# Two layers: gated recurrence, sliding-window attention and memory attention with projections

A Trainium2 kernel in raw Bass, and a series of changes to it. Each change is traced through the code, then its result is given.

In `item_phase`, sync, ACT, DVE and PE run side by side over four memory heads and then eight main items, taken in pairs p = 0 and 1; three main pairs run in a `Fori` loop and the last pair is unrolled. Each item walks 2048 prompt positions in four chunks of 512, with a fifth pass for the eight sample rows. PE projects a branch and a gate from weights split into high and low float32r parts, ACT evacuates them, and DVE forms the gate product in `gz[c % 2]` and multiplies it by the attention or recurrence result, which sync stores to DRAM. Counting semaphores order the engines, with awaited values computed from i, p and c, and `Chain` makes an engine wait for its own instruction. `main_begin` holds the main items until `o_done` has counted all sixteen memory chunks and, in layer 0, until Pool's memsets are done.

## The inputs

The reference program's inputs, by name, type and shape:

~~~text
x_prompt: float32 [1, 2048, 1024]
x_sample: float32 [8, 1, 1024]
cache_mem_k: float32 [2, 8, 256, 4, 128]
cache_mem_v: float32 [2, 8, 256, 4, 128]
state_lru_h: float32 [1, 8, 1024]
state_conv: float32 [1, 8, 3, 1024]
cache_win_k: float32 [8, 128, 2, 64]
cache_win_v: float32 [8, 128, 2, 64]
mem_prompt: float32 [1, 256, 1024]
norm_g: float32 [2, 1024]
w_in: float32 [2, 1024, 3072]
w_out: float32 [2, 1536, 1024]
mem_norm_g: float32 [2, 1024]
w_mem_kv: float32 [2, 1024, 1024]
conv_w: float32 [1, 4, 1024]
conv_b: float32 [1, 1024]
lru_wa: float32 [1, 16, 64, 64]
lru_ba: float32 [1, 1024]
lru_wx: float32 [1, 16, 64, 64]
lru_bx: float32 [1, 1024]
lru_lambda: float32 [1, 1024]
kv_norm_g: float32 [1024]
w_kv: float32 [1024, 256]
sinks: float32 [1, 16]
final_g: float32 [1024]
~~~

## The kernel

This version passes the check below. Parts that the changes do not touch are left out, as marked.

~~~python
import numpy as np
import concourse.bass as bass
from concourse import mybir
from contextlib import ExitStack
F32 = mybir.dt.float32
F32R = mybir.dt.float32r
ALU = mybir.AluOpType
ACT = mybir.ActivationFunctionType
AX_X = mybir.AxisListType.X
D = 1024
KT = D // 128
T = 2048
TT = T // 128
NS = 8
TA = T + NS
CH = 512
NCH = T // CH
DIN = 3072
DMEM = 512
CAT = 1536
NI = CAT // 128
NMH = 4
M = 256
HD = 64
W = 128
NH = 16
EPS = 1e-6
NEG = -1e30
MEM_SCALE = 128 ** -0.5
R_CW, R_CB, R_BA, R_BX, R_LAM, R_G, R_KVG, R_MG, R_ST, R_H0, NR = 0, 4, 5, 6, 7, 8, 10, 11, 13, 37, 45
def ds(start, size):
    return slice(start, start + size) if isinstance(start, int) else bass.ds(start, size)
class Chain:
    def __init__(self, eng, sem, base=0):
        self.eng, self.sem, self.base, self.n = eng, sem, base, 0
    def link(self, ins):
        ins.then_inc(self.sem, 1)
        self.n += 1
        self.eng.wait_ge(self.sem, self.base + self.n)
class Mem:
    def __init__(self, nc, ctx):
        self.nc = nc
        base = 4224 + 32
        ctx.enter_context(nc.sbuf_tensor("fence", [128, (229344 - base) // 4], F32))
        self.HI = base
        self.WS = self.HI + KT * TA * 4
        self.LO = self.WS + 8 * KT * 128 * 4
        self.WK = self.LO + KT * TA * 4
        self.V0 = self.WK + 8192
        self.end = 229344
        f = self.WK
        names = [("ident", [128, 128]), ("prm", [128, KT, NR]), ("dvp", [128, KT, 4]), ("mask", [128, 3, 128]),
                 ("sink_bc", [128, NH]), ("sink_col", [128, 1]), ("eps", [128, 1]), ("stat", [128, 64]),
                 ("bs", [128, NI, NS]), ("gth_s", [128, NI, NS]), ("gh_s", [128, NI, NS]), ("zs", [128, NI, NS]),
                 ("out_t", [128, KT, 20]), ("knew", [128, 256]), ("hprev", [128, 1])]
        for name, shape in names:
            size = int(np.prod(shape[1:])) * 4
            self.__dict__[name] = self.at(name, shape, f)
            f += -(-size // 32) * 32
        self.gap = f + 768
        assert self.gap + 32 <= self.V0
        self.zs_hi = self.at("zs_hi", [128, NI, NS], f, F32R)
        self.zs_lo = self.at("zs_lo", [128, NI, NS], f + 384, F32R)
        assert f + 768 <= self.V0, f + 768 - self.V0
        self.hn = self.at("hn", [128, KT, TA], self.LO)
        self.hn_hi = self.at("hn_hi", [128, KT, TA], self.HI, F32R)
        self.hn_lo = self.at("hn_lo", [128, KT, TA], self.LO, F32R)
        s = KT * 128 * 4
        self.w_raw = [[self.at(f"w_raw{p}{b}", [128, KT, 128], self.WS + (p * 4 + b * 2) * s) for b in range(2)] for p in range(2)]
        self.w_lo = [[self.at(f"w_lo{p}{b}", [128, KT, 128], self.WS + (p * 4 + b * 2) * s, F32R) for b in range(2)] for p in range(2)]
        self.w_hi = [[self.at(f"w_hi{p}{b}", [128, KT, 128], self.WS + (p * 4 + b * 2 + 1) * s, F32R) for b in range(2)] for p in range(2)]
        self.wo_hi = self.at("wo_hi", [128, NI, D], self.HI, F32R)
        self.wo_lo = self.at("wo_lo", [128, NI, D], self.HI + NI * D * 4, F32R)
        assert self.HI + 2 * NI * D * 4 <= self.LO
        self.kT = self.at("kT", [128, (TT + 1) * 128], self.V0 + 8192)
        self.kV = self.at("kV", [128, TT + 1, 128], self.V0 + 8192 + (TT + 1) * 512)
        self.kv_end = self.V0 + 8192 + 2 * (TT + 1) * 512
        self.bank = [ctx.enter_context(nc.psum_tensor(f"bank{i}", [128, 512], F32)) for i in range(8)]
        self.z_d = nc.dram_tensor("z_scratch", (NI, 128, T), F32).ap()
        self.x1_d = nc.dram_tensor("x1_scratch", (TA, D), F32).ap()
        self.kmt_d = nc.dram_tensor("kmt_scratch", (2, 128, NMH * M), F32).ap()
    def at(self, name, shape, off, dt=F32):
        size = int(np.prod(shape[1:])) * 4
        assert off + size <= 229344, (name, off + size)
        return self.nc.alloc_sbuf_tensor_at(name, shape, dt, offset=off)
def bc(ap, n):
    return ap.unsqueeze(ap.ndim).broadcast_to(list(ap.shape) + [n])
def setup_phase(nc, m, sem, A):
    ld, ids, tr, ev = sem("su_ld"), sem("su_id"), sem("su_tr"), sem("su_ev")
    ch, ea, va = sem("su_ch"), sem("su_ea"), sem("su_va")
    rows = m.at("rows", [NR, D], m.V0)
# ... lines 92 to 98 left out
    with nc.Block() as block:
        @block.sync
        def _(sp_):
            for r, n, src in srcs:
                sp_.dma_start(rows[r:r + n, :], src).then_inc(ld, 16)
            sp_.dma_start(m.sink_bc[:, :], A["sinks"].broadcast_to([128, NH])).then_inc(ld, 16)
            for b in range(NS):
                sp_.dma_start(m.sink_col[b * NH:(b + 1) * NH, :], A["sinks"].rearrange("a h -> h a")).then_inc(ld, 16)
            sp_.wait_ge(ld, nld)
        @block.gpsimd
        def _(g):
            g.memset(m.ident[:, :], 0.0).then_inc(ids, 1)
            g.memset(m.mask[:, :, :], 0.0).then_inc(ids, 1)
            g.memset(m.eps[:, :], EPS).then_inc(ids, 1)
            g.wait_ge(ids, 3)
            g.affine_select(out=m.ident[:, :], in_=m.ident[:, :], compare_op=ALU.not_equal, fill=1.0,
                            base=0, pattern=[[-1, 128]], channel_multiplier=1).then_inc(ids, 1)
            g.memset(m.mask[:, 0, :], NEG).then_inc(ids, 1)
            g.affine_select(out=m.mask[:, 1, :], in_=m.mask[:, 1, :], compare_op=ALU.is_gt, fill=NEG,
                            base=0, pattern=[[1, 128]], channel_multiplier=-1).then_inc(ids, 1)
# ... lines 119 to 122 left out
        def _(pe):
            pe.wait_ge(ld, nld)
            pe.wait_ge(ids, 4)
            for k in range(KT):
                last = nc.tensor.transpose(ps[:, k, 0:NR], rows[:, k * 128:(k + 1) * 128], m.ident[0:NR, 0:NR])
            last.then_inc(tr, 1)
        @block.scalar
        def _(act):
            act.wait_ge(ea, 2)
            nc.scalar.activation(sp[:, 1, :], sp[:, 0, :], ACT.Exp).then_inc(va, 1)
# ... lines 133 to 157 left out
def memory_phase(nc, m, sem, A, outs):
# ... lines 159 to 173 left out
    with nc.Block() as block:
# ... lines 175 to 193 left out
        def _(act):
            act.wait_ge(ldx, 16)
            for t in range(2):
                nc.scalar.activation(junk[:, :], x[:, t, :], ACT.Square, accum_out=m.stat[:, t:t + 1]).then_inc(ss, 1)
                act.wait_ge(ss, t + 1)
            nc.scalar.activation(m.stat[:, 2:4], m.stat[:, 0:2], ACT.Sqrt, bias=m.eps[:, :], scale=1.0 / D).then_inc(ss, 1)
            for h in range(2):
                act.wait_ge(tr, h + 1)
# ... lines 202 to 206 left out
            for q in range(2 * KT):
                l = q // KT
                if q % KT == 0:
                    for k in range(KT):
                        if q and k == 0:
                            act.wait_ge(mmd, 4)
                        nc.scalar.activation(hh[:, k, :], hnm[:, k, :], ACT.Copy, scale=m.prm[:, k, R_MG + l:R_MG + l + 1]).then_inc(hhi, 1)
                act.wait_ge(ldw[q % 4], 16 * (q // 4 + 1))
                nc.scalar.activation(wh[:, l, q % KT, :], stage[q % 4][:, :], ACT.Copy).then_inc(whi, 1)
# ... lines 216 to 226 left out
            def evac(i):
                l, mt, h = i // 4, i // 2 % 2, i % 2
                v.wait_ge(mmd, i + 1)
                nc.vector.tensor_copy(kv[l][:, mt, h * 512:(h + 1) * 512], m.bank[4 + i % 2][:, :]).then_inc(kvr, 1)
# ... lines 231 to 276 left out
def input_norm_phase(nc, m, sem, A):
# ... lines 278 to 284 left out
    with nc.Block() as block:
        @block.sync
        def _(s):
            for t in range(TT + 1):
                if t >= 2:
                    s.wait_ge(x2, t - 1)
                n = rows(t)
                src = A["x_prompt"][0, t * 128:(t + 1) * 128, :] if t < TT else A["x_sample"].rearrange("b s d -> (b s) d")
                s.dma_start(x[t % 2][0:n, :], src).then_inc(ldx[t % 2], 16)
        @block.scalar
        def _(act):
            for t in range(TT + 2):
                if t <= TT:
# ... lines 298 to 302 left out
                    act.wait_ge(ss, 2 * t + 1)
                    nc.scalar.activation(st[0:n, 2 + p:3 + p], st[0:n, p:p + 1], ACT.Sqrt, bias=m.eps[0:n, :], scale=1.0 / D).then_inc(ss, 1)
                if t >= 1:
                    u, n = t - 1, rows(t - 1)
# ... lines 307 to 312 left out
        def _(v):
            c = Chain(v, ch)
            for t in range(TT + 1):
                n, p = rows(t), t % 2
                v.wait_ge(ss, 2 * t + 2)
                c.link(nc.vector.reciprocal(st[0:n, 4 + p:5 + p], st[0:n, 2 + p:3 + p]))
                nc.vector.tensor_scalar(y[p][0:n, :], x[p][0:n, :], st[0:n, 4 + p:5 + p], None, ALU.mult).then_inc(x2, 1)
# ... lines 320 to 330 left out
def split_phase(nc, m, sem, l):
    hi = sem(f"sp_hi{l}")
    with nc.Block() as block:
        @block.scalar
        def _(act):
            for k in range(KT):
                nc.scalar.activation(m.hn_hi[:, k, :], m.hn[:, k, :], ACT.Copy, scale=m.prm[:, k, R_G + l:R_G + l + 1]).then_inc(hi, 1)
        @block.vector
        def _(v):
            for k in range(KT):
                v.wait_ge(hi, k + 1)
                nc.vector.scalar_tensor_tensor(m.hn_lo[:, k, :], m.hn[:, k, :], m.prm[:, k, R_G + l:R_G + l + 1],
                                               m.hn_hi[:, k, :].bitcast(F32), ALU.mult, ALU.subtract)
def item_phase(nc, m, sem, l, A):
    P = f"it{l}_"
# ... lines 346 to 350 left out
    S = {n: sem(P + n) for n in names}
# ... lines 352 to 355 left out
    off = [V0]
    def buf(name, shape, dt=F32):
        t = m.at(P + name, shape, off[0], dt)
        off[0] += -(-int(np.prod(shape[1:])) * 4 // 32) * 32
        return t
# ... lines 361 to 378 left out
        qraw, qrot, cs, qf = buf("qraw", [128, CH]), buf("qrot", [128, CH]), buf("cs", [128, 2, CH]), buf("qf", [128, CH])
        p0 = off[0]
        Ps = buf("Ps", [128, 2, 4, 2 * W])
        PTs = buf("PTs", [128, 2, 2, CH])
        sk = buf("sk", [128, 2])
        qT = m.at(P + "qT", [128, CH], m.kv_end)
        vh = m.at(P + "vh", [128, 2, 128], m.kv_end + 2048)
        Pm, kmt = m.at(P + "Pm", [128, 4, M], p0), m.at(P + "kmt", [128, NMH, M], p0 + 4096)
        PTm, vm = m.at(P + "PTm", [128, 2, CH], p0 + 8192), m.at(P + "vm", [128, 2, DMEM], p0 + 12288)
    dv_i = m.at(P + "dv_i", [128, 4], m.gap)
    mx, negm, rs, rinv, es = (m.stat[:, 8 * i:8 * i + 8] for i in range(5))
    sden = m.stat[:, 40:48]
    w_in = A["w_in"][l].rearrange("(k p) n -> p k n", p=128)
    def cols(kind, j):
        if kind == "mem":
            return [[(2048 + 128 * j, 128, 0)], [(2560 + 128 * j, 128, 0)]]
        if l == 0:
            return [[(128 * j, 128, 0)], [(1024 + 128 * j, 128, 0)]]
        return [[(64 * j, 64, 0), (512 + 64 * j, 64, 64)], [(1024 + 64 * j, 64, 0), (1536 + 64 * j, 64, 64)]]
    main_inc = 32 if l == 0 else 64
    def load_w(s, kind, j, p):
        for b, pieces in enumerate(cols(kind, j)):
            for c0, n, o in pieces:
                s.dma_start(m.w_raw[p][b][:, :, o:o + n], w_in[:, :, ds(c0, n)]).then_inc(loaded[p], 16)
        if l == 0 and kind == "main":
            for g, w in enumerate(("lru_wa", "lru_wx")):
                for r in range(2):
                    s.dma_start(bd[p][g][64 * r:64 * r + 64, 64 * r:64 * r + 64],
                                A[w][0].rearrange("n c d -> (n c) d")[ds(128 * j + 64 * r, 64), :]).then_inc(bd_ld[p], 16)
    def loads_before(kind, i, p):
        return 32 * (i + 1) if kind == "mem" else 64 + main_inc * (i + 1)
    def split_act(act, kind, i, p):
        act.wait_ge(loaded[p], loads_before(kind, i, p))
        for b in range(2):
            nc.scalar.activation(m.w_hi[p][b][:, :, :], m.w_raw[p][b][:, :, :], ACT.Copy).then_inc(S["w_hi"], 1)
    def split_dve(v, kind, i, p):
        n = (0 if kind == "mem" else 4) + 2 * i + p
        for b in range(2):
            v.wait_ge(S["w_hi"], 2 * n + b + 1)
            nc.vector.tensor_tensor(m.w_lo[p][b][:, :, :], m.w_raw[p][b][:, :, :], m.w_hi[p][b][:, :, :].bitcast(F32),
                                    ALU.subtract).then_inc(S["w_lo"], 1)
    def next_item(kind, i, p, last):
        if p == 0:
            return kind, i, 1
        if not last:
            return kind, i + 1, 0
        return ("main", 0, 0) if kind == "mem" else None
    def project(pe, kind, i, p, b, c):
        n0 = (0 if kind == "mem" else 4) + p
        K = 10 * i + 5 * n0 + c
        ps = (PB, PG)[b]
        lo, w = (c * CH, CH) if c < NCH else (T, NS)
        pe.wait_ge(S["w_lo"], 4 * i + 2 * n0 + b + 1)
        pe.wait_ge(S["b_free" if b == 0 else "g_free"], K + 1)
        for k in range(KT):
# ... lines 434 to 438 left out
    def evac_gate(act, kind, i, p, c):
# ... lines 440 to 442 left out
        if c < NCH:
            act.wait_ge(S["gz_free"], 8 * i + 4 * n0 + c + 1)
            a, b, w = gh[:, :], gth[:, :], CH
        else:
# ... lines 447 to 449 left out
    def evac_branch(act, kind, i, p, c, dst):
        n0 = (0 if kind == "mem" else 4) + p
        act.wait_ge(S["b_done"], 10 * i + 5 * n0 + c + 1)
        w = CH if c < NCH else NS
        nc.scalar.activation(dst if c < NCH else m.bs[:, 2 * i + n0, :], PB[:, 0:w], ACT.Copy).then_inc(S["b_free"], 1)
    def gate_product(v, kind, i, p, c):
        n0 = (0 if kind == "mem" else 4) + p
        v.wait_ge(S["g_free"], 10 * i + 5 * n0 + c + 2)
        v.wait_ge(stored[c % 2], 64 * i + 32 * n0 + 16 * (c // 2) + 16)
        nc.vector.scalar_tensor_tensor(gz[c % 2][:, :], gth[:, :], 1.0, gh[:, :], ALU.add, ALU.mult).then_inc(S["gz_free"], 1)
    def store_z(s, kind, i, p, c):
        n0 = (0 if kind == "mem" else 4) + p
        s.wait_ge(S["z_ready"], 8 * i + 4 * n0 + c + 1)
        s.dma_start(m.z_d[ds(2 * i + n0, 1), :, c * CH:(c + 1) * CH].rearrange("a p t -> p (a t)"), gz[c % 2][:, :]).then_inc(stored[c % 2], 16)
    def mem_pe(pe, i, p):
        mb = 8 * i + 4 * p
        for c in range(NCH + 1):
            project(pe, "mem", i, p, 0, c)
            if c:
                pe.wait_ge(S["p_ready"], mb + c)
# ... lines 470 to 487 left out
    def mem_act(act, i, p, last):
        mb = 8 * i + 4 * p
        for c in range(NCH + 1):
# ... lines 491 to 496 left out
            if c:
                act.wait_ge(S["t_done"], mb + c)
                nc.scalar.activation(PTm[:, 0, :], T0[:, :], ACT.Copy).then_inc(S["pta_ready"], 1)
            evac_gate(act, "mem", i, p, c)
            if c == 1 and next_item("mem", i, p, last):
                split_act(act, *next_item("mem", i, p, last))
    def mem_dve(v, i, p, last):
# ... lines 504 to 507 left out
        for c in range(NCH + 1):
# ... lines 509 to 517 left out
                for t in range(4):
                    r = nc.vector.tensor_scalar(Pm[:, t, :], Pm[:, t, :], rinv[:, t:t + 1], None, ALU.mult)
                r.then_inc(S["p_ready"], 1)
            if c == 1 and next_item("mem", i, p, last):
                split_dve(v, *next_item("mem", i, p, last))
            if c:
                v.wait_ge(S["t_done"], mb + c)
                nc.vector.tensor_copy(PTm[:, 1, :], T1[:, :]).then_inc(S["ptv_ready"], 1)
                v.wait_ge(S["o_done"], mb + c)
                v.wait_ge(S["gz_free"], mb + c + 1)
                g = gz[(c - 1) % 2]
                nc.vector.tensor_tensor(g[:, :], g[:, :], S2[:, :], ALU.mult).then_inc(S["z_ready"], 1)
        assert chn.n == 8
    def lru_pe(pe, i, p):
        mb = 8 * i + 4 * p
        for c in range(NCH + 1):
            project(pe, "main", i, p, 0, c)
            project(pe, "main", i, p, 1, c)
            if c < NCH:
                if c == 0:
                    pe.wait_ge(bd_ld[p], 64 * (i + 1))
                pe.wait_ge(S["uc_ready"], mb + c + 1)
                nc.tensor.matmul(S0[:, :], bd[p][0][:, :], uc[:, :], start=True, stop=True)
                nc.tensor.matmul(S1[:, :], bd[p][1][:, :], uc[:, :], start=True, stop=True).then_inc(S["ri_done"], 1)
    def lru_act(act, i, p, last):
        mb, f = 8 * i + 4 * p, 2 * i + p
        chn = Chain(act, S["ach"], (2 * i + p) * 5)
        chn.link(nc.scalar.activation(dv_i[:, :], m.dvp[:, ds(f, 1), :].rearrange("p a j -> p (a j)"), ACT.Copy))
        for c in range(NCH + 1):
            evac_branch(act, "main", i, p, c, u_sb[:, 3 + c * CH:3 + (c + 1) * CH] if c < NCH else None)
            if c:
                act.wait_ge(S["q2_ready"], mb + c)
                nc.scalar.activation(q2[:, :], q2[:, :], ACT.Sqrt, scale=0.25).then_inc(S["sq_ready"], 1)
            evac_gate(act, "main", i, p, c)
            if c == 1 and next_item("main", i, p, last):
                split_act(act, *next_item("main", i, p, last))
            if c < NCH:
                act.wait_ge(S["ri_done"], mb + c + 1)
                dv = lambda j: dv_i[:, j:j + 1]
                nc.scalar.activation(thi[:, :], S1[:, :], ACT.Tanh, bias=dv(3), scale=0.5)
                chn.link(nc.scalar.activation(thr[:, :], S0[:, :], ACT.Tanh, bias=dv(2), scale=0.5))
                nc.scalar.activation(aa[c % 2][:, :], thr[:, :], ACT.Exp, bias=dv(0), scale=dv(0))
                nc.scalar.activation(tt_[:, :], thr[:, :], ACT.Tanh, bias=dv(1), scale=dv(1)).then_inc(S["a_ready"], 1)
        assert chn.n == 5
    def lru_dve(v, i, p, last):
        mb, f, n0 = 8 * i + 4 * p, 2 * i + p, 4 + p
        CHN = 6 * NCH
        chn = Chain(v, S["chn"], (2 * i + p) * CHN)
        pr = lambda j: m.prm[:, ds(f, 1), j]
        for c in range(NCH + 1):
            if c < NCH:
                v.wait_ge(S["b_free"], 10 * i + 5 * n0 + c + 2)
                u = lambda k: u_sb[:, c * CH + k:c * CH + k + CH]
                chn.link(nc.vector.tensor_scalar(uc[:, :], u(0), pr(R_CW), pr(R_CB), ALU.mult, ALU.add))
                chn.link(nc.vector.scalar_tensor_tensor(uc[:, :], u(1), pr(R_CW + 1), uc[:, :], ALU.mult, ALU.add))
                chn.link(nc.vector.scalar_tensor_tensor(uc[:, :], u(2), pr(R_CW + 2), uc[:, :], ALU.mult, ALU.add))
                nc.vector.scalar_tensor_tensor(uc[:, :], u(3), pr(R_CW + 3), uc[:, :], ALU.mult, ALU.add).then_inc(S["uc_ready"], 1)
                if c == NCH - 1:
                    nc.vector.tensor_copy(m.out_t[:, ds(f, 1), 1:4].rearrange("p a k -> p (a k)"), u_sb[:, T:T + 3])
            if c:
                d = c - 1
                v.wait_ge(S["sq_ready"], mb + c)
                chn.link(nc.vector.tensor_tensor(m1[:, :], m1[:, :], q2[:, :], ALU.mult))
                init = 0.0 if d == 0 else hh[(d + 1) % 2][:, CH - 1:CH]
                chn.link(nc.vector.tensor_tensor_scan(hh[d % 2][:, :], aa[d % 2][:, :], m1[:, :], init, ALU.mult, ALU.add))
                gate_product(v, "main", i, p, d)
                v.wait_ge(S["gz_free"], 16 + mb + c + 1)
                g = gz[d % 2]
                nc.vector.tensor_tensor(g[:, :], g[:, :], hh[d % 2][:, :], ALU.mult).then_inc(S["z_ready"], 1)
                if d == NCH - 1:
                    nc.vector.tensor_copy(m.out_t[:, ds(f, 1), 0], hh[d % 2][:, CH - 1:CH])
            if c < NCH:
                v.wait_ge(S["a_ready"], mb + c + 1)
                v.wait_ge(S["uc_ready"], mb + c + 1)
                nc.vector.scalar_tensor_tensor(m1[:, :], thi[:, :], 1.0, uc[:, :], ALU.add, ALU.mult)
                chn.link(nc.vector.tensor_tensor(a2[:, :], aa[c % 2][:, :], aa[c % 2][:, :], ALU.mult))
                nc.vector.scalar_tensor_tensor(q2[:, :], a2[:, :], 1.0, tt_[:, :], ALU.add, ALU.mult).then_inc(S["q2_ready"], 1)
            if c == 1 and next_item("main", i, p, last):
                split_dve(v, *next_item("main", i, p, last))
        assert chn.n == CHN, chn.n
    def swa_pe(pe, i, p):
        mb = 8 * i + 4 * p
        for c in range(NCH + 1):
            project(pe, "main", i, p, 0, c)
            if c:
                pe.wait_ge(S["p_ready"], 16 + mb + c)
                for h in range(2):
                    for kt in range(2):
                        for t in range(4):
                            last = nc.tensor.transpose(((T0, T1), (S0, S1))[h][kt][:, t * 128:(t + 1) * 128],
                                                       Ps[:, h, t, kt * 128:(kt + 1) * 128], m.ident[:, :])
                last.then_inc(S["t_done"], 1)
            project(pe, "main", i, p, 1, c)
            if c:
                pe.wait_ge(S["pta_ready"], 16 + mb + c)
                pe.wait_ge(S["ptv_ready"], 16 + mb + c)
                for t in range(4):
                    for h in range(2):
                        for kt in range(2):
                            last = nc.tensor.matmul(T0[64 * h:64 * h + 64, t * 128:(t + 1) * 128],
                                                    kV[:, 4 * (c - 1) + t + kt, 64 * h:64 * h + 64],
                                                    PTs[:, h, kt, t * 128:(t + 1) * 128], start=(kt == 0), stop=(kt == 1))
                last.then_inc(S["o_done"], 1)
            if c < NCH:
                pe.wait_ge(S["q_ready"], mb + c + 1)
                for h in range(2):
                    for t in range(4):
                        last = nc.tensor.matmul(banks_s[2 * h + t // 2][:, (t % 2) * 256:(t % 2 + 1) * 256],
                                                qf[64 * h:64 * h + 64, t * 128:(t + 1) * 128],
                                                kT[64 * h:64 * h + 64, (4 * c + t) * 128:(4 * c + t + 2) * 128], start=True, stop=True)
                last.then_inc(S["s_done"], 1)
    def swa_act(act, i, p, last):
        mb = 8 * i + 4 * p
        for c in range(NCH + 1):
# ... lines 632 to 641 left out
            if c:
                act.wait_ge(S["t_done"], 16 + mb + c)
                nc.scalar.activation(PTs[:, 0, 0, :], T0[:, :], ACT.Copy)
                nc.scalar.activation(PTs[:, 1, 0, :], S0[:, :], ACT.Copy).then_inc(S["pta_ready"], 1)
            evac_gate(act, "main", i, p, c)
            if c == 1 and next_item("main", i, p, last):
                split_act(act, *next_item("main", i, p, last))
    def swa_dve(v, i, p, last):
        mb, f, n0 = 8 * i + 4 * p, 2 * i + p, 4 + p
        CHN = 1 + 5 * NCH
        chn = Chain(v, S["chn"], f * CHN)
        nc.vector.tensor_copy(sk[:, 0:1], m.sink_bc[:, ds(f, 1)])
        chn.link(nc.vector.tensor_copy(sk[:, 1:2], m.sink_bc[:, ds(8 + f, 1)]))
        for c in range(NCH + 1):
            if c:
                v.wait_ge(S["s_done"], 16 + mb + c)
                gate_product(v, "main", i, p, c - 1)
                for h in range(2):
                    for t in range(4):
                        j = 4 * h + t
                        mk = m.mask[:, 0:3:2, :] if c == 1 and t == 0 else m.mask[:, 1:3, :]
                        sc = banks_s[2 * h + t // 2][:, (t % 2) * 256:(t % 2 + 1) * 256].rearrange("p (a k) -> p a k", a=2)
                        r = nc.vector.tensor_tensor_reduce(out=Ps[:, h, t, :].rearrange("p (a k) -> p a k", a=2), in0=sc, in1=mk, scale=1.0,
                                                           scalar=sk[:, h:h + 1], op0=ALU.add, op1=ALU.max, accum_out=mx[:, j:j + 1])
                    chn.link(r)
                    nc.vector.tensor_scalar(negm[:, 4 * h:4 * h + 4], mx[:, 4 * h:4 * h + 4], -1.0, None, ALU.mult).then_inc(S["m_ready"], 1)
# ... lines 668 to 682 left out
                chn.link(nc.vector.tensor_tensor(qrot[:, :], qrot[:, :], cs[:, 1, :], ALU.mult))
                nc.vector.tensor_tensor(qf[:, :], qraw[:, :], qrot[:, :], ALU.add).then_inc(S["q_ready"], 1)
            if c == 1 and next_item("main", i, p, last):
                split_dve(v, *next_item("main", i, p, last))
            if c:
                v.wait_ge(S["t_done"], 16 + mb + c)
                nc.vector.tensor_copy(PTs[:, 0, 1, :], T1[:, :])
                nc.vector.tensor_copy(PTs[:, 1, 1, :], S1[:, :]).then_inc(S["ptv_ready"], 1)
                v.wait_ge(S["o_done"], 16 + mb + c)
                v.wait_ge(S["gz_free"], 16 + mb + c + 1)
                g = gz[(c - 1) % 2]
                nc.vector.tensor_tensor(g[:, :], g[:, :], T0[:, :], ALU.mult).then_inc(S["z_ready"], 1)
        assert chn.n == CHN, chn.n
    def item_sp(s, kind, i, p, last):
        n0 = (0 if kind == "mem" else 4) + p
        nxt = next_item(kind, i, p, last)
        if nxt:
            if not (kind == "mem" and i == 0 and p == 0):
                s.wait_ge(S["g_done"], 10 * i + 5 * n0)
            load_w(s, nxt[0], 2 * nxt[1] + nxt[2], nxt[2])
        mb = 8 * i + 4 * p
        for c in range(NCH + 1):
            if l == 1 and kind == "main" and c < NCH:
                s.wait_ge(S["b_free"], 10 * i + 5 * n0 + c + 2)
                for r in range(4):
                    s.dma_start(qrot[32 * r:32 * r + 32, :], qraw[32 * (r ^ 1):32 * (r ^ 1) + 32, :]).then_inc(S["swap"], 16)
# ... lines 709 to 714 left out
    NP = (NI - NMH) // 2
    def both(f, i, last=False):
        for p in range(2):
            f(i, p, last)
    def engine_loop(eng, mem_item, main_item):
        both(mem_item, 0)
        both(mem_item, 1, True)
        main_begin(eng)
        with eng.Fori(0, NP - 1) as i:
            both(main_item, i)
        both(main_item, NP - 1, True)
    def main_begin(eng):
        eng.wait_ge(S["o_done"], 16)
        if l == 0:
            eng.wait_ge(S["ip_ready"], 3)
    with nc.Block() as block:
        @block.sync
        def _(s):
            s.dma_start(kmt[:, :, :].rearrange("p h m -> p (h m)"), m.kmt_d[l]).then_inc(S["kv_ld"], 16)
            s.dma_start(vm[:, :, :], A["mem_v"][l, 0].rearrange("(t p) h d -> p t (h d)", p=128)).then_inc(S["kv_ld"], 16)
            for p in range(2):
                s.sem_inc(stored[p], 16)
            load_w(s, "mem", 0, 0)
            engine_loop(s, lambda i, p, last: item_sp(s, "mem", i, p, last), lambda i, p, last: item_sp(s, "main", i, p, last))
            for p in range(2):
                s.wait_ge(stored[p], 16 * (NI * NCH // 2 + 1))
        @block.gpsimd
        def _(g):
            if l == 0:
                for p in range(2):
                    for q in range(2):
                        for r in range(2):
                            last = g.memset(bd[p][q][64 * r:64 * r + 64, 64 * (1 - r):64 * (1 - r) + 64], 0.0)
                last.then_inc(S["ip_ready"], 1)
                g.wait_ge(S["ip_ready"], 1)
                g.wait_ge(S["o_done"], 16)
                g.memset(u_sb[:, 0:3], 0.0).then_inc(S["ip_ready"], 2)
        @block.scalar
        def _(act):
            act.sem_inc(S["b_free"], 1)
            act.sem_inc(S["g_free"], 1)
            split_act(act, "mem", 0, 0)
            engine_loop(act, lambda i, p, last: mem_act(act, i, p, last), lambda i, p, last: main_act(act, i, p, last))
        @block.vector
        def _(v):
            v.sem_inc(S["gz_free"], 1)
            split_dve(v, "mem", 0, 0)
            engine_loop(v, lambda i, p, last: mem_dve(v, i, p, last), lambda i, p, last: main_dve(v, i, p, last))
        @block.tensor
        def _(pe):
            engine_loop(pe, lambda i, p, last: mem_pe(pe, i, p), lambda i, p, last: main_pe(pe, i, p))
def sample_lru_phase(nc, m, sem, A, outs):
    ld, cp, ch, ga, mm, ex, sq, tr, ev, st = (sem("sl_" + s) for s in ("ld", "cp", "ch", "ga", "mm", "ex", "sq", "tr", "ev", "st"))
    zb = sem("sl_zb")
    H = m.HI
# ... lines 770 to 774 left out
    R, I = (m.bank[b][:, 0:n].rearrange("p (k s) -> p k s", k=KT) for b in range(2))
# ... lines 776 to 779 left out
    with nc.Block() as block:
        @block.gpsimd
        def _(g):
            g.memset(bd[:, :, :, :], 0.0).then_inc(zb, 1)
# ... lines 784 to 820 left out
        def _(v):
# ... lines 822 to 834 left out
            c.link(nc.vector.tensor_scalar(thr[:, :, :], thr[:, :, :], 1.0, None, ALU.add))
            tt(ea[:, :, :], thr[:, :, :], dv(0), ALU.mult).then_inc(ga, 1)
            tt(et[:, :, :], thr[:, :, :], dv(1), ALU.mult).then_inc(ga, 1)
            v.wait_ge(ex, 2)
            v.wait_ge(cp, 1)
# ... lines 840 to 846 left out
            c.link(nc.vector.tensor_copy(m.out_t[:, :, 4:12], h[:, :, :]))
            nc.vector.tensor_copy(m.out_t[:, :, 12:20], u).then_inc(cp, 1)
            c.link(nc.vector.scalar_tensor_tensor(gz[:, :, :], m.gth_s[:, NMH:NI, :], 1.0, m.gh_s[:, NMH:NI, :], ALU.add, ALU.mult))
            tt(m.zs[:, NMH:NI, :], gz[:, :, :], h[:, :, :], ALU.mult)
# ... lines 851 to 854 left out
def sample_mem_phase(nc, m, sem, l, A):
    P = f"sm{l}_"
# ... lines 857 to 859 left out
    N = NMH * NS
    H = m.LO
# ... lines 862 to 870 left out
    with nc.Block() as block:
        @block.sync
        def _(s):
            for b in range(NS):
                if b >= 2:
                    s.wait_ge(kt_d, b - 1)
                s.dma_start(kb[b % 2][:, :, :], A["cache_mem_k"][l, b].rearrange("(t p) h d -> p t (h d)", p=128)).then_inc(ldk[b % 2], 16)
                s.dma_start(vb[:, b, :, :], A["cache_mem_v"][l, b].rearrange("(t p) h d -> p t (h d)", p=128)).then_inc(ldv, 16)
        @block.tensor
        def _(pe):
            def scores(b):
                pe.wait_ge(kt_e, 2 * (b + 1))
                for h in range(NMH):
                    for t in range(2):
                        last = nc.tensor.matmul(b4[:, t * N + h * NS + b:t * N + h * NS + b + 1], kt[b % 2][:, h, t * 128:(t + 1) * 128],
                                                m.bs[:, h, b:b + 1], start=True, stop=True)
                last.then_inc(s_d, 1)
# ... lines 888 to 916 left out
        def _(act):
            for b in range(NS):
                act.wait_ge(kt_d, b + 1)
                if b >= 2:
                    act.wait_ge(s_d, b - 1)
                for h in range(2):
                    nc.scalar.activation(kt[b % 2][:, 2 * h:2 * h + 2, :], m.bank[2 * (b % 2) + h][:, :].rearrange("p (h k) -> p h k", h=2),
                                         ACT.Copy).then_inc(kt_e, 1)
            act.wait_ge(m_r, 1)
            nc.scalar.activation(pr[:, :], b0[0:N, 0:M], ACT.Exp, bias=st[:, 1:2], scale=MEM_SCALE, accum_out=st[:, 2:3]).then_inc(e_d, 1)
# ... lines 927 to 942 left out
def kv_phase(nc, m, sem, A, outs):
    ldw, tab, st = sem("kv_ldw"), sem("kv_tab"), sem("kv_st")
    whi, wlo, hhi, hlo, mmd, kr, kvv, tr, ev, ch, zz = (sem("kv_" + s) for s in ("whi", "wlo", "hhi", "hlo", "mmd", "kr", "kvv", "tr", "ev", "ch", "zz"))
    H = m.HI
    NK = 256
# ... lines 948 to 960 left out
    with nc.Block() as block:
        @block.sync
        def _(s):
# ... lines 964 to 966 left out
            s.dma_start(outs["wv_s"][:, 0:W - 1], A["cache_win_v"][:, 1:W]).then_inc(st, 16)
            s.wait_ge(kr, TT)
            s.dma_start(outs["wk_p"][0].rearrange("w g d -> w (g d)"), kn[(TT - 1) % 2][:, :, :, :].rearrange("p g h d -> p (g h d)")).then_inc(st, 16)
            s.wait_ge(kvv, TT)
            s.dma_start(outs["wv_p"][0].rearrange("w g d -> w (g d)"), m.kV[:, TT, :]).then_inc(st, 16)
            s.wait_ge(kvv, TT + 2)
            s.dma_start(outs["wk_s"][:, W - 1].rearrange("b g d -> b (g d)"), m.knew[0:NS, 0:128]).then_inc(st, 16)
            s.dma_start(outs["wv_s"][:, W - 1].rearrange("b g d -> b (g d)"), m.knew[0:NS, 128:256]).then_inc(st, 16)
            s.wait_ge(st, 96)
        @block.gpsimd
        def _(gp):
            gp.memset(m.kT[:, 0:128], 0.0).then_inc(zz, 1)
            gp.memset(m.kV[:, 0, :], 0.0).then_inc(zz, 1)
        @block.scalar
        def _(act):
            act.wait_ge(ldw, 16)
            nc.scalar.activation(wh[:, :, :], raw[:, :, :], ACT.Copy).then_inc(whi, 1)
            for t in range(TT + 1):
                n = rows(t)
                if t >= 2:
                    act.wait_ge(mmd, t - 1)
                for k in range(KT):
                    nc.scalar.activation(hh[t % 2][:, k, 0:n], m.hn[:, k, t * 128:t * 128 + n], ACT.Copy, scale=g(k)).then_inc(hhi, 1)
        @block.vector
        def _(v):
            c = Chain(v, ch)
            v.wait_ge(whi, 1)
            nc.vector.tensor_tensor(wl[:, :, :], raw[:, :, :], wh[:, :, :].bitcast(F32), ALU.subtract).then_inc(wlo, 1)
            v.wait_ge(tab, 16)
            def rope(t):
                n, ps = rows(t), kvb[t % 2]
                v.wait_ge(mmd, t + 1)
                if t:
                    v.wait_ge(kr, t)
                k = ps[0:n, 0:128].rearrange("p (g h d) -> p g h d", g=2, h=2)
                cb, sb = (cs[0:n, j, t, :].unsqueeze(1).broadcast_to([n, 2, 32]) for j in range(2))
                for h in range(2):
                    nc.vector.tensor_tensor(t1[0:n, :, h, :], k[:, :, h, :], cb, ALU.mult)
                    r = nc.vector.tensor_tensor(t2[0:n, :, h, :], k[:, :, 1 - h, :], sb, ALU.mult)
                c.link(r)
                out = kn[t % 2][0:n] if t < TT else m.knew[0:n, 0:128].rearrange("p (g h d) -> p g h d", g=2, h=2)
                if t >= 2:
                    v.wait_ge(tr, t - 1)
                for h, op in ((0, ALU.subtract), (1, ALU.add)):
                    r = nc.vector.tensor_tensor(out[:, :, h, :], t1[0:n, :, h, :], t2[0:n, :, h, :], op)
                if t < TT:
                    r.then_inc(kr, 1)
                else:
                    r.then_inc(kvv, 1)
                nc.vector.tensor_copy(m.kV[:, t + 1, :] if t < TT else m.knew[0:n, 128:256], ps[0:n, 128:256]).then_inc(kvv, 1)
            def evac(t):
                v.wait_ge(tr, t + 1)
                nc.vector.tensor_copy(m.kT[:, (t + 1) * 128:(t + 2) * 128], m.bank[2 + t % 2][:, 0:128]).then_inc(ev, 1)
# ... lines 1020 to 1035 left out
        def _(pe):
            pe.wait_ge(wlo, 1)
            def kt_tile(t):
                pe.wait_ge(kr, t + 1)
                if t >= 2:
                    pe.wait_ge(ev, t - 1)
                nc.tensor.transpose(m.bank[2 + t % 2][:, 0:128], kn[t % 2][:, :, :, :].rearrange("p g h d -> p (g h d)"), m.ident[:, :]).then_inc(tr, 1)
            for t in range(TT + 1):
                n = rows(t)
# ... lines 1045 to 1054 left out
def sample_window_phase(nc, m, sem, A):
    ld, sw, kt_d, kt_e, q_r, s_d, s_e, t_d, m_r, e_d, p_r, pt_d, pt_e, o_d, ch, k0 = (sem("sw_" + s) for s in
        "ld sw kt_d kt_e q_r s_d s_e t_d m_r e_d p_r pt_d pt_e o_d ch k0".split())
    H = m.HI
# ... lines 1059 to 1071 left out
    with nc.Block() as block:
        @block.sync
        def _(s):
            for j, (dst, src) in enumerate(((kw, "cache_win_k"), (vw, "cache_win_v"))):
                s.dma_start(dst[1:128, :, :], A[src][:, 1:W].rearrange("b w g d -> w b (g d)")).then_inc(ld, 16)
                for b in range(NS):
                    s.dma_start(dst[0:1, b, :], m.knew[b:b + 1, j * 128:(j + 1) * 128]).then_inc(ld, 16)
            s.dma_start(cs[:, :], A["rope_q"][:, :, T], allow_slow_non_contiguous=True).then_inc(sw, 16)
            for r in range(4):
                s.dma_start(qr[32 * r:32 * r + 32, :, :], u[32 * (r ^ 1):32 * (r ^ 1) + 32, :, :]).then_inc(sw, 16)
        @block.tensor
        def _(pe):
# ... lines 1084 to 1093 left out
            pe.wait_ge(s_e, 1)
            nc.tensor.transpose(m.bank[0][:, 0:128], sT[:, :, :, :].rearrange("p b g j -> p (b g j)"), m.ident[:, :]).then_inc(t_d, 1)
            pe.wait_ge(p_r, 1)
            nc.tensor.transpose(m.bank[1][:, 0:128], pr[:, :], m.ident[:, :]).then_inc(pt_d, 1)
            pe.wait_ge(pt_e, 1)
            for g in range(2):
# ... lines 1100 to 1104 left out
        def _(act):
            act.wait_ge(kt_d, 1)
            for h in range(2):
                nc.scalar.activation(kt[:, 4 * h:4 * h + 4, :], m.bank[h][:, :].rearrange("p (b k) -> p b k", b=4), ACT.Copy).then_inc(kt_e, 1)
            act.wait_ge(m_r, 2)
            nc.scalar.activation(st[:, 4:5], m.sink_col[:, :], ACT.Exp, bias=st[:, 2:3])
            nc.scalar.activation(pr[:, :], m.bank[0][:, 0:128], ACT.Exp, bias=st[:, 2:3], accum_out=st[:, 3:4]).then_inc(e_d, 1)
# ... lines 1112 to 1133 left out
def output_phase(nc, m, sem, l, A, outs):
    P = f"op{l}_"
# ... lines 1136 to 1151 left out
    def wrows(k):
        if k < NMH:
            return [(D + 128 * k, 128, 0)]
        j = k - NMH
        return [(128 * j, 128, 0)] if l == 0 else [(64 * j, 64, 0), (512 + 64 * j, 64, 64)]
    with nc.Block() as block:
        @block.sync
        def _(s):
            for k in range(NI):
                if k >= 4:
                    s.wait_ge(wlo, k - 3)
                for r0, n, o in wrows(k):
                    s.dma_start(stage[k % 4][o:o + n, :], A["w_out"][l, r0:r0 + n, :]).then_inc(ldw[k % 4], 16)
        @block.scalar
        def _(act):
            seen = [0] * 4
            for k in range(NI):
                seen[k % 4] += 16 * len(wrows(k))
                act.wait_ge(ldw[k % 4], seen[k % 4])
                nc.scalar.activation(m.wo_hi[:, k, :], stage[k % 4][:, :], ACT.Copy).then_inc(whi, 1)
        @block.vector
        def _(v):
            for k in range(NI):
                v.wait_ge(whi, k + 1)
                nc.vector.tensor_tensor(m.wo_lo[:, k, :], stage[k % 4][:, :], m.wo_hi[:, k, :].bitcast(F32), ALU.subtract).then_inc(wlo, 1)
            c = Chain(v, zsp)
            nc.vector.tensor_copy(m.zs_hi[:, :, :], m.zs[:, :, :]).then_inc(zsp, 1)
            v.wait_ge(zsp, 1)
            nc.vector.tensor_tensor(m.zs_lo[:, :, :], m.zs[:, :, :], m.zs_hi[:, :, :].bitcast(F32), ALU.subtract)
# ... lines 1181 to 1216 left out
            def split(t):
                act.wait_ge(ldz[t % 2], 16 * (t // 2 + 1))
                if t >= 2:
                    act.wait_ge(mmd, 2 * (t - 1))
                nc.scalar.activation(zh[t % 2][:, :, :], zr[t % 2][:, :, :], ACT.Copy).then_inc(zhi, 1)
# ... lines 1222 to 1246 left out
            def split(t):
                v.wait_ge(zhi, t + 1)
                nc.vector.tensor_tensor(zl[t % 2][:, :, :], zr[t % 2][:, :, :], zh[t % 2][:, :, :].bitcast(F32), ALU.subtract).then_inc(zlo, 1)
# ... lines 1250 to 1296 left out
def build(nc, A, outs):
    with ExitStack() as ctx:
        m = Mem(nc, ctx)
        held = []
        def sem(name):
            held.append(nc.alloc_semaphore(name=name))
            return held[-1]
        def recycle():
            nc.clear_and_free_semaphores(held)
            held.clear()
            nc.all_engine_barrier()
# ... lines 1308 to 1325 left out
_INS = ["x_prompt", "x_sample", "cache_mem_k", "cache_mem_v", "state_lru_h", "state_conv", "cache_win_k", "cache_win_v",
        "mem_prompt", "norm_g", "w_in", "w_out", "mem_norm_g", "w_mem_kv", "conv_w", "conv_b", "lru_wa", "lru_ba",
        "lru_wx", "lru_bx", "lru_lambda", "kv_norm_g", "w_kv", "sinks", "final_g"]
_OUTS = [("y_p", (1, T, D)), ("y_s", (NS, 1, D)), ("mem_k", (2, 1, M, NMH, 128)), ("mem_v", (2, 1, M, NMH, 128)),
# ... lines 1330 to 1344 left out
def kernel(**inputs):
# ... lines 1346 to 1350 left out
    for name, a in [(n, np.ascontiguousarray(inputs[n])) for n in _INS] + [("rope_q", rq), ("rope_k", rk)]:
        arrays[f"in_{name}"] = a
        A[name] = nc.dram_tensor(f"in_{name}", a.shape, mybir.dt.from_np(a.dtype), kind="ExternalInput").ap()
    outs = {n: nc.dram_tensor(f"out_{n}", s, F32, kind="ExternalOutput").ap() for n, s in _OUTS}
# ... lines 1355 to 1358 left out
~~~

## The check

Each version is built for the chip and then run in the instruction-level simulator with its race detector on. The run must end, and the outputs must be finite and agree with the reference within bounds. A version can fail by a data race (a PSUM bank conflict among them), a semaphore race, a deadlock, NaN or inf, wrong values, a read of memory that it has not written, or a refusal by the build. The simulator fills memory that was never written with NaN and refuses most reads of bytes that still belong to an earlier tile.

## Change 1, to the kernel above

~~~diff
--- before.py
+++ after.py
@@ -457,6 +457,7 @@
         v.wait_ge(S["g_free"], 10 * i + 5 * n0 + c + 2)
         v.wait_ge(stored[c % 2], 64 * i + 32 * n0 + 16 * (c // 2) + 16)
         nc.vector.scalar_tensor_tensor(gz[c % 2][:, :], gth[:, :], 1.0, gh[:, :], ALU.add, ALU.mult).then_inc(S["gz_free"], 1)
+        v.wait_ge(S["gz_free"], 8 * i + 4 * n0 + c + 2)
     def store_z(s, kind, i, p, c):
         n0 = (0 if kind == "mem" else 4) + p
         s.wait_ge(S["z_ready"], 8 * i + 4 * n0 + c + 1)
@@ -524,7 +525,6 @@
                 v.wait_ge(S["t_done"], mb + c)
                 nc.vector.tensor_copy(PTm[:, 1, :], T1[:, :]).then_inc(S["ptv_ready"], 1)
                 v.wait_ge(S["o_done"], mb + c)
-                v.wait_ge(S["gz_free"], mb + c + 1)
                 g = gz[(c - 1) % 2]
                 nc.vector.tensor_tensor(g[:, :], g[:, :], S2[:, :], ALU.mult).then_inc(S["z_ready"], 1)
         assert chn.n == 8
~~~

The change adds a wait on `gz_free` at the end of `gate_product`, just after the instruction that raises it, and removes the wait before the final multiply in `mem_dve`. Two things are to be checked: whether the count awaited in `gate_product` equals what its own increment brings `gz_free` to for every item and chunk, and whether `mem_dve` calls `gate_product` for a chunk before multiplying that chunk's `gz`.

`gz_free` starts at 1 through `v.sem_inc(S["gz_free"], 1)`, and every `gate_product` adds 1. An item makes four products, and items run in the order of 2 * i + n0: memory items are 0 to 3, main items 4 to 11. Before chunk c of an item, 8 * i + 4 * n0 + c products have been issued. This product therefore brings the count to 8 * i + 4 * n0 + c + 2, which is the awaited value: 2 for the first product, 49 for the last. DVE issues the raising instruction directly before the wait, so it waits only for that instruction to complete.

In `mem_dve` the removed line made DVE itself wait for `mb + c + 1`. The printed increments of this count are the start value and DVE's own products. The kernel above passes that line, so `mb + c` products had been issued before it, and the last of them belongs to chunk c - 1. The call thus stands ahead of the multiply. Its new wait, with chunk c - 1, is 8 * i + 4 * p + c + 1, the same number, so `gz` is written before it is read.

Verdict: it passes the check.

Result: the version passed the check.

## Change 2, to the kernel above

~~~diff
--- before.py
+++ after.py
@@ -654,8 +654,8 @@
         chn.link(nc.vector.tensor_copy(sk[:, 1:2], m.sink_bc[:, ds(8 + f, 1)]))
         for c in range(NCH + 1):
             if c:
+                gate_product(v, "main", i, p, c - 1)
                 v.wait_ge(S["s_done"], 16 + mb + c)
-                gate_product(v, "main", i, p, c - 1)
                 for h in range(2):
                     for t in range(4):
                         j = 4 * h + t
@@ -689,7 +689,6 @@
                 nc.vector.tensor_copy(PTs[:, 0, 1, :], T1[:, :])
                 nc.vector.tensor_copy(PTs[:, 1, 1, :], S1[:, :]).then_inc(S["ptv_ready"], 1)
                 v.wait_ge(S["o_done"], 16 + mb + c)
-                v.wait_ge(S["gz_free"], 16 + mb + c + 1)
                 g = gz[(c - 1) % 2]
                 nc.vector.tensor_tensor(g[:, :], g[:, :], T0[:, :], ALU.mult).then_inc(S["z_ready"], 1)
         assert chn.n == CHN, chn.n
~~~

The change calls `gate_product` in `swa_dve` before the wait on `s_done` instead of after it, and removes the wait on `gz_free` before the final multiply. Two things are to be checked: whether the waits left between `gate_product` and the multiply order its write of `gz` before that read, and whether the `g_free` and `stored` counts can be reached without DVE having passed `s_done`.

`gate_product` for chunk c - 1 writes `gz[(c - 1) % 2]`. Eight `tensor_tensor_reduce` instructions follow, with `chn.link(r)` after each four, and each link makes DVE wait for an instruction issued after the product. The Trainium skill's VectorE page finds a same-engine read after write stale only with no semaphore between two consecutive ops; a semaphore or one intervening op removes it. Here both links and more than eight ops stand before the multiply, at every c from 1 to 4, so its read of `gz` is ordered.

The product asks for `g_free` at 10 * i + 5 * n0 + c + 1, the gate evacuation of chunk c - 1. PE issues `project(pe, "main", i, p, 1, c)` for that chunk ahead of the matmuls that raise `s_done` to 16 + mb + c. `evac_gate` asks for `gz_free` at 8 * i + 4 * n0 + c, which the preceding product reaches. `stored` asks for the start value and 2 * (2 * i + n0) + (c - 1) // 2 earlier stores of that buffer, fed by earlier multiplies. None of these needs DVE past this `s_done`, so no circle forms.

Verdict: it passes the check.

Result: the version passed the check.

## Change 3, to the kernel above

~~~diff
--- before.py
+++ after.py
@@ -541,8 +541,7 @@
                 nc.tensor.matmul(S1[:, :], bd[p][1][:, :], uc[:, :], start=True, stop=True).then_inc(S["ri_done"], 1)
     def lru_act(act, i, p, last):
         mb, f = 8 * i + 4 * p, 2 * i + p
-        chn = Chain(act, S["ach"], (2 * i + p) * 5)
-        chn.link(nc.scalar.activation(dv_i[:, :], m.dvp[:, ds(f, 1), :].rearrange("p a j -> p (a j)"), ACT.Copy))
+        chn = Chain(act, S["ach"], (2 * i + p) * 4)
         for c in range(NCH + 1):
             evac_branch(act, "main", i, p, c, u_sb[:, 3 + c * CH:3 + (c + 1) * CH] if c < NCH else None)
             if c:
@@ -553,12 +552,12 @@
                 split_act(act, *next_item("main", i, p, last))
             if c < NCH:
                 act.wait_ge(S["ri_done"], mb + c + 1)
-                dv = lambda j: dv_i[:, j:j + 1]
+                dv = lambda j: m.dvp[:, ds(f, 1), j]
                 nc.scalar.activation(thi[:, :], S1[:, :], ACT.Tanh, bias=dv(3), scale=0.5)
                 chn.link(nc.scalar.activation(thr[:, :], S0[:, :], ACT.Tanh, bias=dv(2), scale=0.5))
                 nc.scalar.activation(aa[c % 2][:, :], thr[:, :], ACT.Exp, bias=dv(0), scale=dv(0))
                 nc.scalar.activation(tt_[:, :], thr[:, :], ACT.Tanh, bias=dv(1), scale=dv(1)).then_inc(S["a_ready"], 1)
-        assert chn.n == 5
+        assert chn.n == 4
     def lru_dve(v, i, p, last):
         mb, f, n0 = 8 * i + 4 * p, 2 * i + p, 4 + p
         CHN = 6 * NCH
~~~

The change drops the copy into `dv_i`, lets the activations in `lru_act` take bias and scale straight from `m.dvp`, and counts four chain links per item. Two things are to be checked: whether an activation can take `m.dvp[:, ds(f, 1), j]`, at a loop-dependent offset, as its bias and scale, and whether the base and waits on `S["ach"]` match the links made in every item.

`m.dvp` has shape `[128, KT, 4]`, so `m.dvp[:, ds(f, 1), j]` is a `[128, 1]` column in SBUF, and f = 2 * i + p runs from 0 to 7 inside KT = 8. The Trainium skill's ScalarE page takes bias and scale as immediates or as `[128, 1]` pointer operands. A loop-dependent offset is already in use: ACT's dropped copy read `m.dvp[:, ds(f, 1), :]`, and DVE takes `m.prm[:, ds(f, 1), j]` as a scalar in `lru_dve`. Column j holds the value that `dv_i[:, j:j + 1]` held. The copy read `m.dvp` without a wait, and no printed line of `item_phase` writes it, so the direct reads have no new producer to await.

The remaining link is on `thr`, once for each c below NCH = 4, which meets `assert chn.n == 4`. Items are numbered 2 * i + p, so eight items make 32 links. Link n of an item awaits 4 * (2 * i + p) + n, exactly what its own increment reaches: 1 at the start, 32 at the end. The `Exp` and `Tanh` that read `thr` still follow its link.

Verdict: it passes the check.

Result: the version passed the check.

## Change 4, on top of change 3

~~~diff
--- before.py
+++ after.py
@@ -57,8 +57,6 @@
             size = int(np.prod(shape[1:])) * 4
             self.__dict__[name] = self.at(name, shape, f)
             f += -(-size // 32) * 32
-        self.gap = f + 768
-        assert self.gap + 32 <= self.V0
         self.zs_hi = self.at("zs_hi", [128, NI, NS], f, F32R)
         self.zs_lo = self.at("zs_lo", [128, NI, NS], f + 384, F32R)
         assert f + 768 <= self.V0, f + 768 - self.V0
@@ -385,7 +383,6 @@
         vh = m.at(P + "vh", [128, 2, 128], m.kv_end + 2048)
         Pm, kmt = m.at(P + "Pm", [128, 4, M], p0), m.at(P + "kmt", [128, NMH, M], p0 + 4096)
         PTm, vm = m.at(P + "PTm", [128, 2, CH], p0 + 8192), m.at(P + "vm", [128, 2, DMEM], p0 + 12288)
-    dv_i = m.at(P + "dv_i", [128, 4], m.gap)
     mx, negm, rs, rinv, es = (m.stat[:, 8 * i:8 * i + 8] for i in range(5))
     sden = m.stat[:, 40:48]
     w_in = A["w_in"][l].rearrange("(k p) n -> p k n", p=128)
@@ -457,6 +454,7 @@
         v.wait_ge(S["g_free"], 10 * i + 5 * n0 + c + 2)
         v.wait_ge(stored[c % 2], 64 * i + 32 * n0 + 16 * (c // 2) + 16)
         nc.vector.scalar_tensor_tensor(gz[c % 2][:, :], gth[:, :], 1.0, gh[:, :], ALU.add, ALU.mult).then_inc(S["gz_free"], 1)
+        v.wait_ge(S["gz_free"], 8 * i + 4 * n0 + c + 2)
     def store_z(s, kind, i, p, c):
         n0 = (0 if kind == "mem" else 4) + p
         s.wait_ge(S["z_ready"], 8 * i + 4 * n0 + c + 1)
@@ -524,7 +522,6 @@
                 v.wait_ge(S["t_done"], mb + c)
                 nc.vector.tensor_copy(PTm[:, 1, :], T1[:, :]).then_inc(S["ptv_ready"], 1)
                 v.wait_ge(S["o_done"], mb + c)
-                v.wait_ge(S["gz_free"], mb + c + 1)
                 g = gz[(c - 1) % 2]
                 nc.vector.tensor_tensor(g[:, :], g[:, :], S2[:, :], ALU.mult).then_inc(S["z_ready"], 1)
         assert chn.n == 8
@@ -573,6 +570,8 @@
                 nc.vector.scalar_tensor_tensor(uc[:, :], u(3), pr(R_CW + 3), uc[:, :], ALU.mult, ALU.add).then_inc(S["uc_ready"], 1)
                 if c == NCH - 1:
                     nc.vector.tensor_copy(m.out_t[:, ds(f, 1), 1:4].rearrange("p a k -> p (a k)"), u_sb[:, T:T + 3])
+            if c == 1 and next_item("main", i, p, last):
+                split_dve(v, *next_item("main", i, p, last))
             if c:
                 d = c - 1
                 v.wait_ge(S["sq_ready"], mb + c)
@@ -580,7 +579,6 @@
                 init = 0.0 if d == 0 else hh[(d + 1) % 2][:, CH - 1:CH]
                 chn.link(nc.vector.tensor_tensor_scan(hh[d % 2][:, :], aa[d % 2][:, :], m1[:, :], init, ALU.mult, ALU.add))
                 gate_product(v, "main", i, p, d)
-                v.wait_ge(S["gz_free"], 16 + mb + c + 1)
                 g = gz[d % 2]
                 nc.vector.tensor_tensor(g[:, :], g[:, :], hh[d % 2][:, :], ALU.mult).then_inc(S["z_ready"], 1)
                 if d == NCH - 1:
@@ -591,8 +589,6 @@
                 nc.vector.scalar_tensor_tensor(m1[:, :], thi[:, :], 1.0, uc[:, :], ALU.add, ALU.mult)
                 chn.link(nc.vector.tensor_tensor(a2[:, :], aa[c % 2][:, :], aa[c % 2][:, :], ALU.mult))
                 nc.vector.scalar_tensor_tensor(q2[:, :], a2[:, :], 1.0, tt_[:, :], ALU.add, ALU.mult).then_inc(S["q2_ready"], 1)
-            if c == 1 and next_item("main", i, p, last):
-                split_dve(v, *next_item("main", i, p, last))
         assert chn.n == CHN, chn.n
     def swa_pe(pe, i, p):
         mb = 8 * i + 4 * p
@@ -653,8 +649,8 @@
         chn.link(nc.vector.tensor_copy(sk[:, 1:2], m.sink_bc[:, ds(8 + f, 1)]))
         for c in range(NCH + 1):
             if c:
+                gate_product(v, "main", i, p, c - 1)
                 v.wait_ge(S["s_done"], 16 + mb + c)
-                gate_product(v, "main", i, p, c - 1)
                 for h in range(2):
                     for t in range(4):
                         j = 4 * h + t
@@ -688,7 +684,6 @@
                 nc.vector.tensor_copy(PTs[:, 0, 1, :], T1[:, :])
                 nc.vector.tensor_copy(PTs[:, 1, 1, :], S1[:, :]).then_inc(S["ptv_ready"], 1)
                 v.wait_ge(S["o_done"], 16 + mb + c)
-                v.wait_ge(S["gz_free"], 16 + mb + c + 1)
                 g = gz[(c - 1) % 2]
                 nc.vector.tensor_tensor(g[:, :], g[:, :], T0[:, :], ALU.mult).then_inc(S["z_ready"], 1)
         assert chn.n == CHN, chn.n
@@ -745,7 +740,6 @@
                         for r in range(2):
                             last = g.memset(bd[p][q][64 * r:64 * r + 64, 64 * (1 - r):64 * (1 - r) + 64], 0.0)
                 last.then_inc(S["ip_ready"], 1)
-                g.wait_ge(S["ip_ready"], 1)
                 g.wait_ge(S["o_done"], 16)
                 g.memset(u_sb[:, 0:3], 0.0).then_inc(S["ip_ready"], 2)
         @block.scalar
@@ -995,8 +989,6 @@
             def rope(t):
                 n, ps = rows(t), kvb[t % 2]
                 v.wait_ge(mmd, t + 1)
-                if t:
-                    v.wait_ge(kr, t)
                 k = ps[0:n, 0:128].rearrange("p (g h d) -> p g h d", g=2, h=2)
                 cb, sb = (cs[0:n, j, t, :].unsqueeze(1).broadcast_to([n, 2, 32]) for j in range(2))
                 for h in range(2):
~~~

The change removes `gap` and `dv_i`, moves the `gz_free` waits into `gate_product`, calls `split_dve` earlier in `lru_dve` and `gate_product` earlier in `swa_dve`, and drops waits on `ip_ready` and `kr`. Two things are to be checked: whether `rope` overwrites `t1` and `t2` only after their previous reads, and whether `lru_act` can raise `w_hi` for `split_dve` before `lru_dve` runs `gate_product` at `c == 1`.

`rope` links its writes of `t1` and `t2`, reads both in the subtract and add, copies into `kV`, and only then does DVE issue the next `rope`, which writes them. By the Trainium skill VectorE's queue is strict FIFO and results leave eight slices after their inputs, but with the wait on `kr` dropped no wait orders the next `rope`'s writes after those reads. In the first main item at `c == 1`, `split_dve` awaits `w_hi` at 11 with 10 raised. ACT splits only after `evac_gate`, which awaits `gz_free` at 18 with 17 raised, and the missing product stands behind `split_dve`: a deadlock.

Something breaks earlier. `main_begin` holds all main items for `ip_ready` at 3, and the `u_sb` memset raises two of these. Before that memset Pool now waits only for `o_done`, which PE raises without waiting for Pool. The GPSIMD page says consecutive Pool instructions are no barrier between cores. It also says that core k serves partitions 16k to 16k + 15 of every instruction. Counted from each instruction's start, as the detector counts, partition 64 falls to core 0 in `last`, which starts at 64, and to core 4 in the `u_sb` memset, which starts at 0. Two cores write those partitions, at different bytes but with no semaphore wait to order them, and the detector counts that as a race, though on a chip sixteen chunks of work separate them.

Verdict: it fails with a data race.

Result: the version failed with a data race.

~~~text
RaceCondition: Serialization hazard (Pool instruction with Q7 core 0 writing SBUF partitions 64-79 then Pool instruction with Q7 core 4 writing SBUF partitions 64-79): the earlier instruction is Pool instruction #20 and engine Pool is only synchronized with Pool instructions through #12 when the current instruction issues; two Q7 cores both reading, or both writing, the same 16 SBUF partitions at the same time can corrupt data and hang the Pool engine (seen on trn2 hardware). Make the Pool engine wait for the earlier instruction's completion before it issues the current one.
Earlier instruction:
I-1509 :  PL Memset out=[dt.float32@it0_bd11_1270_set+8192:[[128, 64], [1, 64]]] mode=Const constant=0  update:S[it0_ip_ready]++1
Current instruction:
[cut]
~~~
